# A change to a kernel

A Trainium2 kernel in raw Bass. Each change is traced through the code before it is run; then its result is given, and at the end why.

## The inputs

From the reference program:

~~~python
D_MODEL = 1024
BATCH = 1
SEQ = 256
DEPTH = 2
DEC_BATCH = 8
DEC_SEQ = 4
PAST_LEN = 1024
PAGE_SIZE = 128
N_AB = (DEPTH + 1) // 2
N_C = DEPTH // 2
MLA_HEADS = 8
Q_LORA = 384
KV_LORA = 256
NOPE_DIM = 64
ROPE_DIM = 32
QK_DIM = NOPE_DIM + ROPE_DIM
V_DIM = 64
ROPE_THETA = 10000.0
Q_BLOCK = 128
GLA_HEADS = 4
GLA_DK = 128
GLA_DV = 128
GLA_GATE_RANK = 16
GLA_TAU = 16.0
GLA_CHUNK = 64
S5_GROUP = 16
S5_GROUPS = D_MODEL // S5_GROUP
S5_STATE = 64
DT_MIN = 0.001
DT_MAX = 0.1
D_FF = 4 * D_MODEL
PLE_DIM = 256
EPS = 1e-6
IN_SPLITS = (Q_LORA, KV_LORA, ROPE_DIM, GLA_HEADS * GLA_DK, GLA_HEADS * GLA_DK,
             GLA_HEADS * GLA_DV, GLA_GATE_RANK, GLA_HEADS * GLA_DV)
IN_AB = sum(IN_SPLITS)
MIX_AB = MLA_HEADS * V_DIM + GLA_HEADS * GLA_DV
kernel_name = 'mla_gla_s5_hybrid_step'
~~~

The reference program's inputs, by name, type and shape:

~~~text
x_prompt: float32 [1, 256, 1024]
x_sample: float32 [8, 4, 1024]
cache_ckv: float32 [1, 80, 128, 256]
cache_kpe: float32 [1, 80, 128, 32]
state_gla: float32 [1, 8, 4, 128, 128]
state_s5_re: float32 [1, 8, 64, 64]
state_s5_im: float32 [1, 8, 64, 64]
page_table: int32 [8, 8]
p_prompt: float32 [2, 1, 256, 256]
p_sample: float32 [2, 8, 4, 256]
g_norm_ab: float32 [1, 1024]
w_in_ab: float32 [1, 1024, 2736]
g_qlat: float32 [1, 384]
w_uq: float32 [1, 384, 768]
g_kvlat: float32 [1, 256]
w_ukv: float32 [1, 256, 1024]
g_qh: float32 [1, 96]
g_kh: float32 [1, 96]
w_gla_a2: float32 [1, 16, 512]
b_gla_a: float32 [1, 512]
g_gla_o: float32 [1, 128]
w_out_ab: float32 [1, 1024, 1024]
g_norm_c: float32 [1, 1024]
s5_a_re: float32 [1, 64, 64]
s5_a_im: float32 [1, 64, 64]
s5_log_dt: float32 [1, 64]
s5_b_re: float32 [1, 64, 64, 16]
s5_b_im: float32 [1, 64, 64, 16]
s5_c_re: float32 [1, 64, 16, 64]
s5_c_im: float32 [1, 64, 16, 64]
s5_d: float32 [1, 1024]
w_glu: float32 [1, 1024, 2048]
g_norm_mlp: float32 [2, 1024]
w_up: float32 [2, 1024, 4096]
w_down: float32 [2, 4096, 1024]
g_norm_ple: float32 [2, 1024]
w_ple_gate: float32 [2, 1024, 1024]
w_ple_proj: float32 [2, 256, 1024]
~~~

## The kernel

This version passes the check below. Parts that the changes do not touch are left out, as marked.

~~~python
from contextlib import ExitStack
import numpy as np
import concourse.bass as bass
from concourse import mybir
F32 = mybir.dt.float32
F32R = mybir.dt.float32r
I32 = mybir.dt.int32
ALU = mybir.AluOpType
ACT = mybir.ActivationFunctionType
AX = mybir.AxisListType
P = 128
D, DB = 1024, 8
TP, NS, TS = 256, 8, 4
TN = NS * TS
T = TP + TN
H, NOPE, ROPE, VD = 8, 64, 32, 64
QK = NOPE + ROPE
QB, KB = 3, 2
# ... lines 19 to 25 stand in the diff
SB = 32
J = TP // TS + NS
JP = TP // TS
# ... lines 29 to 33 left out
UNITS = (["cq01", "cq2kv0", "kv1x"] + ["gq0", "gq1", "gk0", "gk1", "gv0", "gv1", "gr0", "gr1"]
# ... lines 35 to 38 left out
U = {n: i for i, n in enumerate(UNITS)}
# ... lines 40 to 47 left out
CONST, NCONST = lay([("ident", 128), ("tri", 128), ("tri4", 32), ("causal", 384), ("newmask", 32),
# ... lines 49 to 53 left out
AB, NAB = lay([("wuq", QB * H * QK), ("wuk", KB * 512), ("wuv", KB * 512), ("cqn", QB * T), ("ckvn", KB * T),
# ... lines 55 to 62 left out
        self.of = {}
# ... lines 64 to 68 left out
        self.of[name] = (kind, bank, n + 1, self.freed[bank], readers)
        self.order[kind] += 1
        self.freed[bank] += readers
def plan():
# ... lines 73 to 109 left out
    def pairs(lo, hi):
        for p in range(lo, hi):
            main(("ke", p, 0))
            main(("ke", p, 1))
            side(("sc", p))
# ... lines 115 to 132 left out
    pairs(13, 14)
# ... lines 134 to 136 left out
    for h in range(GH):
        main(("go", h), 2)
        pairs(14 + h, 15 + h)
        side(("oss", h))
        side(("su", h, 0))
        side(("su", h, 1))
    pairs(18, 21)
    side("mT0")
    pairs(21, 22)
    side("mB0", 2)
    pairs(22, 26)
    main("ol0")
    pairs(26, 27)
    side("oT0", 2)
    pairs(27, NP)
    side("mT1")
    side("mB1", 2)
    main("ol1")
    side("oT1", 2)
    side("oa")
    for i in range(8):
# ... lines 158 to 185 left out
def program(nc, ins, outs):
    g = plan()
    ctx = ExitStack()
    with ctx:
        sb = lambda name, n, dt=F32: ctx.enter_context(nc.sbuf_tensor(name, [P, n], dt))
        sem = lambda name: ctx.enter_context(nc.semaphore(name))
# ... lines 192 to 201 left out
        nT, pT, arena = whole["nT"], whole["pT"], whole["arena"]
# ... lines 203 to 205 left out
        const = sb("const", NCONST)
# ... lines 207 to 209 left out
        table = sb("table", NS * NPG, I32)
# ... lines 211 to 213 left out
        def view(buf, offset, size, **shape):
            v = buf[:, offset:offset + size]
            if shape:
                keys = list(shape)
                v = v.rearrange("p (" + " ".join(keys) + ") -> p " + " ".join(keys), **{k: shape[k] for k in keys})
            return v
# ... lines 220 to 225 left out
        n3 = view(nT, 0, DB * T, b=DB, t=T)
# ... lines 227 to 240 left out
        gr = ab("gr", h=GH, t=T)
        gv = ab("gv", t=3, n=512)
        S = ab("S", k=NPG, b=NS, c=32)
        ksq = ab("ksq", s=2, h=H, n=NOPE)
# ... lines 245 to 251 stand in the diff
        kpen = ab("kpen")
        ctok = ab("ctok")
        snew = ab("snew", b=NS, h=H, t=TS)
# ... lines 255 to 257 left out
        kto, pgo, So = AB["temp"][0], AB["pages"][0], AB["S"][0]
# ... lines 259 to 297 left out
        Bre, Bim = s5("Bre", s=SB, i=4, c=32), s5("Bim", s=SB, i=4, c=32)
# ... lines 299 to 311 left out
        hi_parts = [split[f"hi{i}"][:, :] for i in range(HI)]
        nhi = view(split["nhi"], 0, DB * T, b=DB, t=T)
        phi = view(split["phi"], 0, 2 * T, b=2, t=T)
        as_whole = lambda ap: ap.bitcast(F32)
        ustk = view(arena, a20, SB * J, s=SB, j=J)
        to = a20 + SB * J
        rcos, rsin, mag = (view(arena, to + SB * JP * i, SB * JP, s=SB, j=JP) for i in range(3))
        rt = [view(arena, to + SB * JP * 2 + 1024 * i, 1024) for i in range(2)]
        vs0 = to + 3 * SB * JP
        vs = view(arena, vs0, 512, r=2, s=SB, b=NS)
        fin0 = vs0 + 512
# ... lines 323 to 330 stand in the diff
        coef = s5("coef")
# ... lines 332 to 341 stand in the diff
         vmask_ready, gmix_ready, ckpe_squared, ckpe_scaled, ckpe_ready, m_ready, diag_ready, p_all, states_ready, ksum_ready, ssq_ready, kfactor_ready,
         gate_exp, h_gated, s5_exp, s5_sin, s5_lambda, s5_angle, b_power, c_power, b_copied, c_copied, pow_done, x_start, scan_ready,
         hi_ready, unit_split, n_hi, n_split, a_hi, a_split, p_hi, p_split, gate_ready, pool_step, rotation_ready, turned_back, toep_d, x_ready) = sems(
            "ones_set ga_one value_ones qbd_zero s5_zero toep_zero sq_ready n_ready cqn_ready ckvn_ready kpeg_ready kpe_squared kper_ready qh_ready kh_ready "
            "qbd_ready qpe_ready negmax_ready p_exp p_ready softplus_ready lg_ready diff_ready decay_ready gla_ready "
            "vmask_ready gmix_ready ckpe_squared ckpe_scaled ckpe_ready m_ready diag_ready p_all states_ready ksum_ready ssq_ready kfactor_ready "
            "gate_exp h_gated s5_exp s5_sin s5_lambda s5_angle b_power c_power b_copied c_copied pow_done x_start scan_ready "
            "hi_ready unit_split n_hi n_split a_hi a_split p_hi p_split gate_ready pool_step rotation_ready turned_back toep_d x_ready")
        unit_in = [sem(f"unit_in{i}") for i in range(RING)]
        s0_in = [sem(f"s0_in{i}") for i in range(2)]
# ... lines 352 to 359 stand in the diff
            kind, bank, n = g.of[name][:3]
            eng.wait_ge(main_ready if kind == "main" else side_ready, n)
            return PS[bank]
        def bank_of(name):
            return evacuated[g.of[name][1]]
        def copied(eng, name, n=None):
            _, bank, _, before, readers = g.of[name]
            eng.wait_ge(evacuated[bank], before + (readers if n is None else n))
        def unit_done(u):
            n = UNITS[u]
            last = {"cq01": "cq1", "cq2kv0": "ckv0", "kv1x": "kpe"}.get(n)
            if last is None:
                if n[:2] in ("gq", "gk", "gr"):
                    last = (n[:2], 2 * int(n[2]) + 1)
                elif n[:2] == "gv":
                    last = ("gv", int(n[2]), 2)
                elif n[:3] == "out":
                    last = ("out", 2 * int(n[3:]) + 1)
                elif n[:2] == "up":
                    last = ("up", int(n[2]), 2 * int(n[4:]) + 1)
                elif n[:4] == "down":
                    last = ("down", int(n[4]), int(n[6:]) // 2)
                elif n[:4] == "proj":
                    last = ("proj", int(n[4]), 7)
                elif n[:4] == "gate":
                    last = ("gate", int(n[4]), 2 * int(n[6:]) + 1)
# ... lines 386 to 401 stand in the diff
            for i in range(2):
                sp.dma_start(hT[:, half * i:half * i + half], ins["x"][:, half * i:half * i + half]).then_inc(x_in[i], 16)
            sp.dma_start(par[:, :], ins["param"]).then_inc(params_in, 16)
            def weights(lo, hi):
                for u in range(lo, hi):
                    if u >= RING:
                        sp.wait_ge(main_ready, unit_done(u - RING))
                    sp.dma_start(ring[u % RING][:, :], ins["stream"][u]).then_inc(unit_in[u % RING], 16)
            def page(n):
                return sp.value_load(table2[0:1, n:n + 1], min_val=0, max_val=POOL - 1)
            def page_pairs(lo, hi):
                for p in range(lo, hi):
                    if p >= 4:
                        sp.wait_ge(side_ready, g.of[("sc", p - 4)][2])
# ... lines 416 to 429 stand in the diff
            sp.dma_start(table2[0:1, :], ins["table"]).then_inc(table2_in, 16)
# ... lines 431 to 450 stand in the diff
            for i, v in enumerate((1.0 / 1024, 1.0 / 96, 1.0 / 128, 1.0)):
                pool.memset(ones[:, i * P:(i + 1) * P], v).then_inc(ones_set, 1)
            pool.memset(eps[:, :], EPS).then_inc(ones_set, 1)
            pool.memset(ga[0:32, :], 1.0).then_inc(ga_one, 1)
            pool.memset(ctok[:, 256:257], 1.0).then_inc(value_ones, 1)
            pool.memset(ab("qbd"), 0.0).then_inc(qbd_zero, 1)
# ... lines 457 to 467 stand in the diff
            pool.dma_start(lin[0:17, :], ins["lin"]).then_inc(lin_in, 16)
            pool.dma_start(pT[:, :], ins["p"][0]).then_inc(p_in0, 16)
            pool.wait_ge(ckvn_ready, 1)
            pool.dma_start(outs["ckv"], ab("ckvn")).then_inc(out_done, 16)
            copied(pool, "kpe")
            pool.dma_start(outs["kpe"], kpen[64:96, :]).then_inc(out_done, 16)
            pool.wait_ge(main_ready, g.of[("att", H - 1)][2])
            for h in range(GH + 1):
                if h >= 2:
                    copied(pool, ("su", h - 2, 0))
                    copied(pool, ("su", h - 2, 1))
                    pool.dma_start(outs["gla_s"][h - 2], s0[h % 2].rearrange("p b v -> p (b v)")).then_inc(s0_out[h % 2], 16)
                if h < GH:
                    if h >= 2:
                        pool.wait_ge(s0_out[h % 2], 16 * (h // 2))
                    pool.dma_start(s0[h % 2].rearrange("p b v -> p (b v)"), ins["s0"][h]).then_inc(s0_in[h % 2], 16)
            for h in range(GH):
                copied(pool, ("gs", h, 1))
            for h in range(GH):
                pool.dma_start(outs["gla_p"][h], st[:, h, 3]).then_inc(out_done, 16)
            copied(pool, ("su", GH - 1, 0))
            copied(pool, ("su", GH - 1, 1))
# ... lines 490 to 495 stand in the diff
                pool.wait_ge(s0_out[i], 16 * GH // 2)
            for i, n in enumerate(("b_re", "b_im")):
                pool.dma_start(arena[:, to0 + 512 * i:to0 + 512 * i + 512], ins[n]).then_inc(s5raw_in, 16)
            for i, n in enumerate(("c_re", "c_im")):
                pool.dma_start(arena[:, to0 + 1024 + 512 * i:to0 + 1536 + 512 * i], ins[n]).then_inc(s5raw_in, 16)
# ... lines 501 to 503 left out
            for i in range(8):
                pool.wait_ge(main_ready, g.of[("down", 0, i)][2])
            step = [0]
            def link(ins):
                step[0] += 1
                ins.then_inc(pool_step, 1)
# ... lines 510 to 526 left out
            while n < JP:
# ... lines 528 to 534 left out
                if n < JP:
                    squared(power[1 - at], power[at])
                at = 1 - at
            link(pool.tensor_copy(mag, bc(cf(4).unsqueeze(2), [P, SB, JP])))
# ... lines 539 to 544 stand in the diff
                if i == 0:
                    pool.wait_ge(sq_ready, 32)
                    copied(pool, ("ss", 3))
                z = zs[i % 2]
                pool.tensor_tensor(pq[0], z, bc(rcos[:, blk].unsqueeze(1), [P, 2, 4, JP]), ALU.mult)
                pool.memset(X[:, :, blk, 0:1], 0.0)
                link(pool.tensor_tensor(pq[1], z, bc(rsin[:, blk].unsqueeze(1), [P, 2, 4, JP]), ALU.mult))
                pool.tensor_tensor(X[:, 0, blk, 1:JP + 1], pq[0][:, 0], pq[1][:, 1], ALU.subtract)
                link(pool.tensor_tensor(X[:, 1, blk, 1:JP + 1], pq[0][:, 1], pq[1][:, 0], ALU.add))
                pool.tensor_copy(fin[:, :, blk], X[:, :, blk, JP]).then_inc(turned_back, 1)
            pool.wait_ge(states_ready, 1)
            pool.wait_ge(x_ready, 8)
            pool.dma_start(outs["s5_p"], arena[:, fin0:fin0 + 64]).then_inc(out_done, 16)
            pool.dma_start(outs["s5_s"], arena[:, vs0:vs0 + 512]).then_inc(out_done, 16)
            pool.dma_start(pT[:, :], ins["p"][1]).then_inc(p_in1, 16)
            pool.wait_ge(h_gated, 24)
            pool.dma_start(outs["y"], hT[:, :]).then_inc(out_done, 16)
            pool.wait_ge(out_done, 16 * (2 + GH + 2 + 1))
        @block.tensor
        def _(pe):
# ... lines 565 to 569 left out
            def ready(ins, name):
                ins.then_inc(main_ready if g.of[name][0] == "main" else side_ready, 1)
# ... lines 572 to 575 left out
            def sumsq(k):
                ps = bank(("ss", k))
                for b in range(DB):
# ... lines 579 to 582 left out
                    else:
                        mm.then_inc(sumsq_step, 1)
# ... lines 585 to 588 left out
            def project_split(name, w, col, width, rhs, wait=None, blocks=DB, last=True, first=True):
# ... lines 590 to 603 left out
            def project(name, w, col, m, width, rhs, wait=None, base=0, off=0, blocks=DB, last=True, first=True):
# ... lines 605 to 613 left out
            def norm_wait(k):
                return lambda b: pe.wait_ge(n_ready, 8 * k + b + 1)
# ... lines 616 to 646 left out
            pe.wait_ge(const_in, 16)
# ... lines 648 to 651 left out
            perm = cst("perm")
# ... lines 653 to 660 left out
            pe.wait_ge(w_in, 16)
# ... lines 662 to 714 left out
            def values(h):
# ... lines 716 to 720 left out
                lo = 64 * (h % 2)
# ... lines 722 to 726 left out
                else:
                    mm.then_inc(atto_half, 1)
            ps = bank("qa")
            pe.wait_ge(wukT_in, 16)
# ... lines 731 to 737 left out
            def pairs(lo, hi):
                for p in range(lo, hi):
                    if p == 0:
                        copied(pe, "qa")
                        pe.wait_ge(qpe_ready, 4)
                        pe.wait_ge(ckpe_ready, 4)
                    b = p // 4
                    pe.wait_ge(page_in[p % 4], 32 * (p // 4 + 1))
                    sc = bank(("sc", p))
                    pe.matmul(sc[:, 0:64], kpe[:, p // 2], qpe[:, b, 2 * (p % 2):2 * (p % 2) + 2].rearrange("p j c -> p (j c)"),
                              start=True, stop=False, skip_group_check=True)
                    for j in range(2):
                        ps = bank(("ke", p, j))
                        for k in range(KB):
                            mm = pe.matmul(ps[:, :], pages[:, p % 4, j, k], wuk[:, k], start=k == 0, stop=k == KB - 1)
                            if k == KB - 1:
                                ready(mm, ("ke", p, j))
                            mm = pe.matmul(sc[:, 32 * j:32 * j + 32], pages[:, p % 4, j, k], qabs[:, k, b], start=False,
                                           stop=j == 1 and k == KB - 1, skip_group_check=True)
                    ready(mm, ("sc", p))
# ... lines 758 to 766 left out
            pe.wait_ge(lin_in, 16)
# ... lines 768 to 793 left out
            for h in range(GH):
                copied(pe, ("ktok", h))
                for half in range(2):
                    ps = bank(("gs", h, half))
                    lo = 64 * half
# ... lines 799 to 802 left out
            for h in range(GH):
# ... lines 804 to 810 left out
                for b in range(NS):
                    lo = TP + TS * b
# ... lines 813 to 829 left out
            def rows_of_maxima(c):
                pe.wait_ge(m_ready, c + 1)
                ps = bank(f"mT{c}")
                ready(pe.transpose(ps[:, 0:P], mx[:, P * c:P * c + P], ident), f"mT{c}")
            def maxima_everywhere(c):
                pe.wait_ge(diag_ready, c + 1)
                ps = bank(f"mB{c}")
                ready(pe.matmul(ps[:, 0:P], o1, diag[:, P * c:P * c + P], start=True, stop=True), f"mB{c}")
            def weighted_values(c):
# ... lines 839 to 856 stand in the diff
                for k in range(KB):
                    mm = pe.transpose(ps[:, P * k:P * k + P], onorm[:, c, P * k:P * k + P], ident)
                ready(mm, f"oT{c}")
            pairs(18, 21)
# ... lines 861 to 871 stand in the diff
            latents_up(1)
            ps = bank("oa")
            copied(pe, "oT0")
            copied(pe, "oT1")
            for h in range(H):
                lo, co = 64 * (h % 2), TN * (h // 2)
                for k in range(KB):
                    mm = pe.matmul(ps[lo:lo + 64, co:co + TN], wuv[:, k, VD * h:VD * h + VD], olat[:, k, h].rearrange("p b t -> p (b t)"),
                                   start=h < 2 and k == 0, stop=k == KB - 1, skip_group_check=True)
            ready(mm, "oa")
            copied(pe, "oa")
            copied(pe, ("atto", 3))
            pe.wait_ge(gmix_ready, GH)
# ... lines 885 to 888 left out
            def mlp(L):
                sumsq(1 + 3 * L)
                if L == 1:
# ... lines 892 to 895 left out
                    for i in range(8):
                        for half in range(2):
                            w = split_unit(f"down{L}_{2 * i + half}")
                            project_split(("down", L, i), w, 0, P, lambda k: (a2hi[:, 16 * half + k], a2lo[:, 16 * half + k]),
                                          (lambda k: pe.wait_ge(a_split, 16 * half + k + 1)) if i == 0 else None,
# ... lines 901 to 932 left out
            def ple(L):
# ... lines 934 to 943 left out
                pe.wait_ge(p_in0, 16)
# ... lines 945 to 947 left out
                    if i % 2 == 0:
                        w = unit(f"gate{L}_{i // 2}")
                    project(("gate", L, i), w, P * (i % 2), P, 256, nk, norm_wait(2 + 3 * L) if i == 0 else None)
# ... lines 951 to 963 stand in the diff
                        blk = 2 * i + s
                        mm = pe.matmul(ps[:, (2 * s + r) * J:(2 * s + r) * J + J], bm[:, blk].rearrange("p i c -> p (i c)"), ustk[:, blk],
                                       start=s == 0 and r == 0, stop=s == 1 and r == 1, skip_group_check=True)
                ready(mm, ("v5", i))
            def outputs(i):
                ps = bank(("y5", i))
                for s in range(4):
                    pe.matmul(ps[:, s * J:s * J + J], toep[:, 4 * i + s].rearrange("p i c -> p (i c)"), ustk[:, 4 * i + s],
# ... lines 972 to 992 left out
        def _(act):
            step = [0]
            def link(ins):
                step[0] += 1
                ins.then_inc(act_step, 1)
# ... lines 998 to 1001 left out
            def square(k, b):
# ... lines 1003 to 1008 left out
                    if b >= 4:
                        act.wait_ge(sumsq_step, 7 * k + b - 3)
# ... lines 1011 to 1035 left out
            act.wait_ge(kpe_in, 16 * NS * NPG)
            act.activation(kpesq.rearrange("p g k -> p (g k)"), ab("kpe"), ACT.Square).then_inc(ckpe_squared, 1)
            for i in range(GH):
                ps = result(act, ("gr", i))
                act.activation(gr[:, i], ps[:, 0:T], ACT.Exp, scale=-1.0).then_inc(bank_of(("gr", i)), 1)
# ... lines 1041 to 1060 left out
            def squared_keys(lo, hi):
                for n in range(2 * lo, 2 * hi):
# ... lines 1063 to 1066 left out
                    act.activation(ksq[:, n % 2].rearrange("p h n -> p (h n)"), ps[:, :], ACT.Square).then_inc(bank_of(name), 1)
            for h in range(H):
# ... lines 1069 to 1075 left out
                if h >= 2:
                    if h % 2 == 0:
                        act.wait_ge(atto_half, h // 2)
                    else:
                        act.wait_ge(main_ready, g.of[("atto", (h - 2) // 2)][2])
# ... lines 1081 to 1104 left out
            for h in range(GH):
# ... lines 1106 to 1108 left out
                if h >= 2:
                    act.wait_ge(gmix_ready, h - 1)
# ... lines 1111 to 1132 left out
            def hi_unit(u):
                while parts[0] <= min(u - SPLIT, len(UNITS) - 1 - SPLIT):
                    v = parts[0]
                    parts[0] += 1
                    act.wait_ge(unit_in[(v + SPLIT) % RING], 16 * ((v + SPLIT) // RING + 1))
                    if v >= HI:
                        act.wait_ge(main_ready, unit_done(v + SPLIT - HI))
                    act.activation(hi_parts[v % HI], ring[(v + SPLIT) % RING][:, :], ACT.Copy).then_inc(hi_ready, 1)
            def n_hi_parts(wait):
                for b in range(DB):
                    wait(b)
                    act.activation(nhi[:, b], n3[:, b], ACT.Copy).then_inc(n_hi, 1)
# ... lines 1145 to 1159 left out
            act.wait_ge(params_in, 16)
            copied(act, "oa")
            act.wait_ge(out_done, 16 * (2 + GH))
# ... lines 1163 to 1171 left out
            for e in range(4):
# ... lines 1173 to 1176 left out
                for r, dst in enumerate((Bre, Bim)):
                    for half in range(2):
                        lo = 64 * half
                        act.activation(dst[lo:lo + 64, :, 3 - e, 16 * half:16 * half + 16], src[r][lo:lo + 64], ACT.Copy).then_inc(b_copied, 1)
            for e in range(5):
# ... lines 1182 to 1185 left out
                for r, dst in enumerate((Cre, Cim)):
                    for half in range(2):
                        lo = 64 * half
# ... lines 1189 to 1199 left out
            for i in range(0, 16, 2):
                ps = result(act, ("BT", i))
                act.activation(Bre[:, 2 * i:2 * i + 4].rearrange("p s i c -> p (s i c)"), ps[:, :], ACT.Copy).then_inc(bank_of(("BT", i)), 1)
            squares(2)
            rsqrt(rs[:, :], ("ss", 2))
# ... lines 1205 to 1212 stand in the diff
                act.activation(vs[:, :, 2 * i:2 * i + 2], ps[:, 0:4 * J].rearrange("p (s r j) -> p r s j", s=2, r=2)[:, :, :, JP:J],
                               ACT.Copy).then_inc(bank_of(("v5", i)), 1)
            for i in range(-3, 8):
                if i + 3 < 8:
                    sample_inputs(2 * i + 6)
                    sample_inputs(2 * i + 7)
                if i >= 0:
                    act.wait_ge(turned_back, i + 1)
# ... lines 1221 to 1233 stand in the diff
            n_hi_parts(lambda b: act.wait_ge(n_ready, 32 + b + 1))
            def a_hi_part(i):
                copied(act, ("up", 1, i))
                act.activation(a2hi[:, i], a2[:, i], ACT.Copy).then_inc(a_hi, 1)
            for i in range(FB):
                hi_unit(U["up1_0"] + i // 2 + 2)
# ... lines 1240 to 1243 left out
            act.wait_ge(p_in1, 16)
# ... lines 1245 to 1252 left out
            n_hi_parts(lambda b: act.wait_ge(n_ready, 40 + b + 1))
            gates(16, [("gate", 1, i) for i in range(8)], lambda i: U[f"gate1_{i // 2}"])
        @block.vector
        def _(dve):
            step = [0]
            V = nc.vector
            def link(ins):
                step[0] += 1
                ins.then_inc(dve_step, 1)
                dve.wait_ge(dve_step, step[0])
            def norm(k, gain):
                copied(dve, ("ss", k))
                for b in range(DB):
# ... lines 1266 to 1269 left out
                    V.scalar_tensor_tensor(o, x, gain[:, b:b + 1], r, ALU.mult, ALU.mult).then_inc(n_ready, 1)
            dve.wait_ge(params_in, 16)
# ... lines 1272 to 1278 left out
            for i in range(2):
                ps = result(dve, f"ckv{i}")
                copied(dve, f"ckv{i}", 1)
                V.tensor_scalar(ckvn[:, i], ps[:, 0:T], prm("g_kvlat")[:, i:i + 1], None, ALU.mult).then_inc(bank_of(f"ckv{i}"), 1)
            for name, n, x, done in (("cqss", QB, cqn, cqn_ready), ("ckvss", KB, ckvn, ckvn_ready)):
                copied(dve, name)
                V.tensor_tensor(x, x, bc((tA if n == QB else tB).unsqueeze(1), [P, n, T]), ALU.mult).then_inc(done, 1)
# ... lines 1286 to 1293 left out
            dve.wait_ge(const_in, 16)
# ... lines 1295 to 1307 left out
            for i in range(GH):
# ... lines 1309 to 1312 left out
                V.tensor_tensor(gr[:, i], gr[:, i], ps[:, 0:T], ALU.mult).then_inc(bank_of(("gr", i)), 1)
# ... lines 1314 to 1324 left out
            dve.wait_ge(const_in, 16)
# ... lines 1326 to 1345 left out
            for par2 in range(2):
                lo = 64 * par2
# ... lines 1348 to 1359 left out
            def key_sums(lo, hi):
                for p in range(lo, hi):
                    b, k = p // 4, 2 * (p % 4)
                    for j in range(2):
                        copied(dve, ("ke", p, j))
                        V.tensor_reduce(ssq[:, (k + j) * NS + b], ksq[:, j], AX.X, ALU.add).then_inc(ksum_ready, 1)
                    ps = result(dve, ("sc", p))
                    V.tensor_copy(S[:, k:k + 2, b], ps[:, 0:64].rearrange("p (j c) -> p j c", j=2)).then_inc(bank_of(("sc", p)), 1)
            for h in range(H):
                o = 32 * (h % 2)
                ps = result(dve, ("att", h))
                if h >= 2:
                    dve.wait_ge(side_ready, g.of[("attT", h - 2)][2])
# ... lines 1373 to 1400 left out
            for c in range(NCH):
                lo = GC * c
                V.tensor_tensor(dT[:, :, lo:lo + GC], bT[:, :, lo:lo + GC], bc(bT[:, :, lo + GC // 2 - 1:lo + GC // 2], [P, GH, GC]), ALU.subtract)
                V.tensor_tensor(kd[:, :, lo:lo + GC], bc(bT[:, :, lo + GC - 1:lo + GC], [P, GH, GC]), bT[:, :, lo:lo + GC], ALU.subtract)
            for b in range(NS):
                lo = TP + TS * b
# ... lines 1407 to 1431 left out
            for h in range(GH):
                if h >= 1:
                    dve.wait_ge(side_ready, g.of[("su", h - 1, 1)][2])
# ... lines 1435 to 1443 left out
                V.tensor_tensor(mix[:, 4 + h], ogt[:, h], gr[:, h], ALU.mult).then_inc(gmix_ready, 1)
                link(V.tensor_tensor(s0[h % 2], s0[h % 2], bc(ebl[:, h, TP + TS - 1:T:TS].unsqueeze(2), [P, NS, GD]), ALU.mult))
                for c in range(2):
                    ps = result(dve, ("su", h, c))
                    V.tensor_tensor(s0[h % 2][:, 4 * c:4 * c + 4], s0[h % 2][:, 4 * c:4 * c + 4], ps[:, :].rearrange("p (b v) -> p b v", v=GD),
                                    ALU.add).then_inc(bank_of(("su", h, c)), 1)
            def four(x, c):
                return x[:, :, 4 * c:4 * c + 4]
            def key_squares(c):
                last = ("sc", 16 * c + 15)
# ... lines 1454 to 1457 left out
                V.tensor_tensor(four(ss, c), four(ss, c), bc(four(kp, c).unsqueeze(3), [P, NPG, 4, H]), ALU.add).then_inc(ssq_ready, 1)
# ... lines 1459 to 1473 left out
            def less_maxima(c):
                ps = result(dve, f"mB{c}")
                Sc = four(S, c).rearrange("p k b c -> p k (b c)")
                V.tensor_tensor(Sc, Sc, bc(ps[:, 0:P].unsqueeze(1), [P, NPG, P]), ALU.subtract).then_inc(bank_of(f"mB{c}"), 1)
                new = ab("snew")[0:TN, P * c:P * c + P]
                V.tensor_tensor(new, new, ps[0:TN, 0:P], ALU.subtract).then_inc(bank_of(f"mB{c}"), 1)
            def over_sums(c):
                ps = result(dve, f"ol{c}")
                link(V.reciprocal(rl[:, c:c + 1], ps[:, 256:257]))
                V.tensor_scalar(onorm[:, c], ps[:, 0:256], rl[:, c:c + 1], None, ALU.mult).then_inc(bank_of(f"ol{c}"), 1)
# ... lines 1484 to 1488 left out
            key_sums(18, 19)
            key_squares(0)
            key_sums(19, 20)
            scaled_scores(0)
            key_sums(20, 21)
# ... lines 1494 to 1504 stand in the diff
            less_maxima(1)
            over_sums(1)
# ... lines 1507 to 1513 left out
            def up(L, which):
# ... lines 1515 to 1519 left out
            def lo_unit(u):
                while parts[0] <= min(u - SPLIT, len(UNITS) - 1 - SPLIT):
                    v = parts[0]
                    parts[0] += 1
                    dve.wait_ge(hi_ready, v + 1)
                    x = ring[(v + SPLIT) % RING]
                    V.tensor_tensor(lo_parts[(v + SPLIT) % RING][:, :], x[:, :], as_whole(hi_parts[v % HI]), ALU.subtract).then_inc(unit_split, 1)
            def n_lo(k, b):
                dve.wait_ge(n_hi, 8 * k + b + 1)
                V.tensor_tensor(nlo[:, b], n3[:, b], as_whole(nhi[:, b]), ALU.subtract).then_inc(n_split, 1)
            def norm_split(k, gain, use):
                copied(dve, ("ss", k))
                for b in range(DB + 1):
                    if b < DB:
                        V.scalar_tensor_tensor(n3[:, b], h3[:, b], gain[:, b:b + 1], rs[:, :], ALU.mult, ALU.mult).then_inc(n_ready, 1)
# ... lines 1535 to 1560 left out
            def s5_prepare():
# ... lines 1562 to 1604 left out
                def cmul(out, x, cr, ci, done):
# ... lines 1606 to 1611 left out
                    V.tensor_tensor(out[1], t16[0], t16[1], ALU.add).then_inc(done, 1)
                dve.wait_ge(s5raw_in, 64)
# ... lines 1614 to 1632 left out
            dve.wait_ge(toep_zero, 1)
            for i in range(8):
                ps = result(dve, ("G", i))
# ... lines 1636 to 1656 stand in the diff
                    name = ("v5", 2 * i + j)
                    ps = result(dve, name)
                    copied(dve, name, 1)
                    blk = slice(4 * i + 2 * j, 4 * i + 2 * j + 2)
                    v = ps[:, 0:4 * J].rearrange("p (s r j) -> p r s j", s=2, r=2)[:, :, :, 0:JP]
                    two = slice(2 * j, 2 * j + 2)
                    V.tensor_tensor(z[:, :, two], v, bc(rcos[:, blk].unsqueeze(1), [P, 2, 2, JP]), ALU.mult).then_inc(bank_of(name), 1)
# ... lines 1664 to 1672 left out
                for r in range(2):
                    w = V.tensor_tensor_scan(flat(zs[i % 2][:, r]), flat(mag[:, 4 * i:4 * i + 4]), flat(z[:, r]), 0.0, ALU.mult, ALU.add)
# ... lines 1675 to 1679 left out
            for i in range(12, 16):
                copied(dve, ("v5", i), 1)
            for o in range(2):
# ... lines 1683 to 1691 stand in the diff
            for i in range(FB + 1):
                up_split(i)
            dve.wait_ge(p_hi, 1)
            V.tensor_tensor(plo, p3, as_whole(phi), ALU.subtract).then_inc(p_split, 1)
            for i in range(8):
                lo_unit(U["down1_0"] + 2 * i + 3)
                add_to_h([("down", 1, i)], i)
            norm_split(5, prm("g_ple1"), 2)
            gated(16, [("proj", 1, i) for i in range(8)], [("gate", 1, i) for i in range(8)], unit_of=lambda i: U[f"gate1_{i // 2}"])
def constants():
# ... lines 1702 to 1714 left out
    half = ROPE // 2
    perm = np.zeros((P, P))
# ... lines 1717 to 1734 left out
def arrays(a):
# ... lines 1736 to 1746 left out
    cq, ckv, kpe, gq, gk, gv, ga, gr = (win[:, at[i]:at[i + 1]] for i in range(8))
# ... lines 1748 to 1807 left out
def kernel(**inputs):
# ... lines 1809 to 1812 left out
    ins = {k: nc.dram_tensor(f"in_{k}", v.shape, mybir.dt.from_np(v.dtype), kind="ExternalInput").ap() for k, v in data.items()}
# ... lines 1814 to 1817 left out
    def tokens(m, b):
        return m.reshape(-1, b, T).transpose(2, 1, 0).reshape(T, -1)
    y, ckv, kpe = tokens(got["y"], DB), tokens(got["ckv"], KB), got["kpe"].T
# ... lines 1821 to 1827 left out
~~~

## The check

Each version is built for the chip and then run in the instruction-level simulator with its race detector on. The run must end, and the outputs must be finite and agree with the reference within bounds. A version can fail by a data race, a semaphore race, a deadlock, NaN or inf, wrong values, a read of memory that it has not written, or a refusal by the build. The simulator fills memory that was never written with NaN and refuses most reads of bytes that still belong to an earlier tile.

## Change 1, to the kernel above

~~~diff
--- before.py
+++ after.py
@@ -19,7 +19,7 @@
 PAGE, NPG, POOL = 128, 8, 80
 NG = NS * NPG // 4
 NP = NS * NPG // 2
-SLOTS = 23
+SLOTS = 34
 GH, GD, GC = 4, 128, 64
 NCH = TP // GC
 FB = 32
@@ -245,7 +245,8 @@
         ssq = ab("ssq", n=NS * NPG, h=H)
         qabs = ab("qabs", k=KB, b=NS, c=32)
         pages = ab("pages", s=4, j=2, k=KB, n=PAGE)
-        cpages = view(arena, AB["temp"][0], SLOTS * 257, s=SLOTS, n=257)
+        cpages = view(arena, AB["gr"][0], SLOTS * 257, s=SLOTS, n=257)
+        assert AB["gr"][0] + SLOTS * 257 <= AB["ksq"][0]
         kpe = ab("kpe", g=NG, k=PAGE)
         qbd = ab("qbd", b=NS, k=4, c=8)
         ga = ab("ga")
@@ -323,8 +324,9 @@
         fin = view(arena, fin0, 64, r=2, s=SB)
         X = view(arena, b0, 2 * SB * 128, r=2, s=SB, j=128)
         x0v = view(pT, 0, 512, r=2, s=SB, b=NS)
-        zq = [view(nT, 512 * i, 512, r=2, s=4, j=JP) for i in range(2)]
-        zs = [view(nT, 1024 + 512 * i, 512, r=2, s=4, j=JP) for i in range(2)]
+        zq = [view(nT, DB * T // 2 + 512 * i, 512, r=2, s=4, j=JP) for i in range(2)]
+        zs = [view(const, CONST["perm"][0] + 512 * i, 512, r=2, s=4, j=JP) for i in range(2)]
+        assert CONST["perm"][0] + 1024 <= CONST["page4"][0]
         zt = view(tmp, 0, 512, r=2, s=4, j=JP)
         pq = [view(sq, 512 * i, 512, r=2, s=4, j=JP) for i in range(2)]
         xt = view(sq, 0, 1024, o=2, r=2, s=SB, b=NS)
@@ -332,10 +334,8 @@
         cf = lambda i: coef[:, 32 * i:32 * (i + 1)]
         def sems(names):
             return [sem(n) for n in names.split()]
-        (const_in, params_in, w_in, lin_in, p_in0, p_in1, kpe_in, table_in, wukT_in, s5raw_in, x0_in, stack_in,
-         unstack_in, out_done) = sems("const_in params_in w_in lin_in p_in0 p_in1 kpe_in table_in wukT_in s5raw_in x0_in "
-                                      "stack_in unstack_in out_done")
-        main_ready, side_ready, sumsq_step, atto_half, cpage_used = sems("main_ready side_ready sumsq_step atto_half cpage_used")
+        (const_in, params_in, w_in, lin_in, p_in0, p_in1, kpe_in, table_in, wukT_in, s5raw_in, x0_in, out_done) = sems("const_in params_in w_in lin_in p_in0 p_in1 kpe_in table_in wukT_in s5raw_in x0_in  out_done")
+        main_ready, side_ready, sumsq_step, atto_half = sems("main_ready side_ready sumsq_step atto_half")
         dve_step, act_step = sems("dve_step act_step")
         (ones_set, ga_one, value_ones, qbd_zero, s5_zero, toep_zero, sq_ready, n_ready, cqn_ready, ckvn_ready, kpeg_ready, kpe_squared, kper_ready, qh_ready, kh_ready,
          qbd_ready, qpe_ready, negmax_ready, p_exp, p_ready, softplus_ready, lg_ready, diff_ready, decay_ready, gla_ready,
@@ -352,8 +352,9 @@
         s0_out = [sem(f"s0_out{i}") for i in range(2)]
         page_in = [sem(f"page_in{i}") for i in range(4)]
         x_in = [sem(f"x_in{i}") for i in range(2)]
+        stack_in, unstack_in = ([sem(f"{n}_in{i}") for i in range(2)] for n in ("stack", "unstack"))
         table2_in = sem("table2_in")
-        cpage_in = [sem(f"cpage_in{i}") for i in range(SLOTS)]
+        values_in = [sem(f"values_in{i}") for i in range(2)]
         evacuated = [sem(f"evacuated{i}") for i in range(8)]
         block = ctx.enter_context(nc.Block())
         def result(eng, name):
@@ -386,16 +387,27 @@
                 else:
                     last = ("glu_g", int(n[3:]))
             return g.of[last][2]
-        def stack(eng, tokens):
+        def value_pages(eng, page, which):
+            for n in which:
+                if n >= SLOTS:
+                    eng.wait_ge(main_ready, g.of["ol0"][2])
+                eng.dma_start(cpages[:, n % SLOTS, 0:256], ins["ckv"][bass.ds(page(n), 1)].rearrange("o p n -> (o p) n")).then_inc(values_in[n // 32], 16)
+        def stacked(i, q, half):
+            return (ustk[32 * i:32 * i + 32].rearrange("p (b q) j -> p b q j", q=4)[:, 4 * half:4 * half + 4, q],
+                    n3[32 * q:32 * q + 32, 4 * half:4 * half + 4, i * J:(i + 1) * J])
+        def stack(eng, tokens, half):
+            eng.wait_ge(n_ready, 28 + 4 * half)
             for i in tokens:
                 for q in range(4):
-                    eng.dma_start(ustk[32 * i:32 * i + 32].rearrange("p (b q) j -> p b q j", q=4)[:, :, q],
-                                  n3[32 * q:32 * q + 32, :, i * J:(i + 1) * J]).then_inc(stack_in, 16)
-        def unstack(eng, tokens):
+                    to, frm = stacked(i, q, half)
+                    eng.dma_start(to, frm).then_inc(stack_in[half], 16)
+        def unstack(eng, tokens, half):
+            for i in range(4 * half, 4 * half + 4):
+                copied(eng, ("y5", i))
             for i in tokens:
                 for q in range(4):
-                    eng.dma_start(n3[32 * q:32 * q + 32, :, i * J:(i + 1) * J],
-                                  ustk[32 * i:32 * i + 32].rearrange("p (b q) j -> p b q j", q=4)[:, :, q]).then_inc(unstack_in, 16)
+                    frm, to = stacked(i, q, half)
+                    eng.dma_start(to, frm).then_inc(unstack_in[half], 16)
         @block.sync
         def _(sp):
             half = DB * T // 2
@@ -416,14 +428,6 @@
                     for j in range(2):
                         sp.dma_start(pages[:, p % 4, j].rearrange("p k n -> p (k n)"),
                                      ins["ckvT"][bass.ds(page(2 * p + j), 1)].rearrange("o p n -> (o p) n")).then_inc(page_in[p % 4], 16)
-            def value_pages(lo, hi):
-                for n in range(lo, hi):
-                    m = n - SLOTS
-                    if m >= 0:
-                        sp.wait_ge(cpage_used, m + 1 if m < 31 else m)
-                    if m >= 31:
-                        sp.wait_ge(main_ready, g.of["ol0"][2])
-                    sp.dma_start(cpages[:, n % SLOTS, 0:256], ins["ckv"][bass.ds(page(n), 1)].rearrange("o p n -> (o p) n")).then_inc(cpage_in[n % SLOTS], 16)
             first = U["up0_0"] + 1
             weights(0, RING)
             sp.dma_start(const[:, :], ins["const"]).then_inc(const_in, 16)
@@ -431,20 +435,13 @@
             weights(RING, first)
             sp.wait_ge(table2_in, 16)
             sp.wait_ge(main_ready, g.of["kpss"][2])
-            page_pairs(0, 22)
-            sp.wait_ge(gmix_ready, GH)
-            copied(sp, ("su", GH - 1, 1))
-            value_pages(0, SLOTS)
-            page_pairs(22, 30)
-            value_pages(SLOTS, 32)
-            page_pairs(30, NP)
-            value_pages(32, NS * NPG)
+            page_pairs(0, NP)
+            value_pages(sp, page, range(SLOTS + 1, NS * NPG, 2))
             weights(first, U["glu4"] + 1)
-            sp.wait_ge(n_ready, 32)
-            stack(sp, range(2))
-            for i in range(8):
-                copied(sp, ("y5", i))
-            unstack(sp, range(2))
+            for half in range(2):
+                stack(sp, range(2), half)
+            unstack(sp, range(4), 0)
+            unstack(sp, range(2), 1)
             weights(U["glu4"] + 1, len(UNITS))
         @block.gpsimd
         def _(pool):
@@ -457,11 +454,11 @@
             pool.memset(ab("qpe"), 0.0).then_inc(qbd_zero, 1)
             pool.dma_start(table[0:1, :], ins["table"]).then_inc(table_in, 16)
             pool.wait_ge(table_in, 16)
-            def page(b, k):
-                return pool.value_load(table[0:1, b * NPG + k:b * NPG + k + 1], min_val=0, max_val=POOL - 1)
+            def page(n):
+                return pool.value_load(table[0:1, n:n + 1], min_val=0, max_val=POOL - 1)
             for i in range(NG):
                 for j in range(4):
-                    pg = page(i // 2, 4 * (i % 2) + j)
+                    pg = page(4 * i + j)
                     pool.dma_start(kpe[32 * j:32 * j + 32, i, :], ins["kpeT"][bass.ds(pg, 1)].rearrange("o p k -> (o p) k")).then_inc(kpe_in, 16)
             pool.dma_start(arena[:, 0:AB["cqn"][0]], ins["wu"]).then_inc(w_in, 16)
             pool.dma_start(arena[:, So + 1024:So + 2048], ins["wukT"]).then_inc(wukT_in, 16)
@@ -490,6 +487,7 @@
             pool.dma_start(outs["gla_s"][GH - 1], s0[(GH - 1) % 2].rearrange("p b v -> p (b v)")).then_inc(s0_out[(GH - 1) % 2], 16)
             pool.wait_ge(gmix_ready, GH)
             pool.memset(cpages[:, :, 256:257], 1.0).then_inc(value_ones, 1)
+            value_pages(pool, page, list(range(SLOTS)) + list(range(SLOTS, NS * NPG, 2)))
             copied(pool, "oa")
             pool.wait_ge(out_done, 16 * (2 + GH))
             for i in range(2):
@@ -539,6 +537,8 @@
             pool.memset(mag[:, :, 0:1], 0.0).then_inc(rotation_ready, 1)
             pool.wait_ge(main_ready, g.of[("proj", 0, 7)][2])
             pool.dma_start(pT[:, 0:512], ins["x0"]).then_inc(x0_in, 16)
+            for half in range(2):
+                stack(pool, range(3, 4), half)
             for i in range(8):
                 blk = slice(4 * i, 4 * i + 4)
                 pool.wait_ge(scan_ready, i + 1)
@@ -839,18 +839,15 @@
                 pe.wait_ge(p_all, 2 * c + 2)
                 copied(pe, "ctok")
                 pe.wait_ge(value_ones, 2)
+                pe.wait_ge(values_in[c], 16 * 32)
                 ps = bank(f"ol{c}")
                 pe.matmul(ps[:, 0:257], snf[0:TN, P * c:P * c + P], ctok[0:TN, :], start=True, stop=False, skip_group_check=True)
                 for n in range(32 * c, 32 * c + 32):
-                    pe.wait_ge(cpage_in[n % SLOTS], 16 * (n // SLOTS + 1))
                     b, kk = n // NPG, n % NPG
                     at = 32 * (b - 4 * c)
                     last = n == 32 * c + 31
                     mm = pe.matmul(ps[at:at + 32, 0:257], S[:, kk, b], cpages[:, n % SLOTS], start=False, stop=last, skip_group_check=True)
-                    if last:
-                        ready(mm, f"ol{c}")
-                    else:
-                        mm.then_inc(cpage_used, 1)
+                ready(mm, f"ol{c}")
             def latents_up(c):
                 copied(pe, f"ol{c}")
                 ps = bank(f"oT{c}")
@@ -861,11 +858,11 @@
             rows_of_maxima(0)
             pairs(21, 22)
             maxima_everywhere(0)
-            pairs(22, 26)
+            pairs(22, 27)
             weighted_values(0)
-            pairs(26, 27)
+            pairs(27, 28)
             latents_up(0)
-            pairs(27, NP)
+            pairs(28, NP)
             rows_of_maxima(1)
             maxima_everywhere(1)
             weighted_values(1)
@@ -951,13 +948,13 @@
             mlp(0)
             ple(0)
             sumsq(3)
-            pe.wait_ge(stack_in, 256)
             for i in range(16):
                 copied(pe, ("BT", i))
             for i in range(8):
                 copied(pe, ("G", i))
             pe.wait_ge(toep_d, 1)
             def inputs(i):
+                pe.wait_ge(stack_in[i // 8], 256)
                 ps = bank(("v5", i))
                 for s in range(2):
                     for r, bm in enumerate((Bre, Bim)):
@@ -1205,8 +1202,8 @@
             gates(0, [("gate", 0, i) for i in range(8)])
             squares(3)
             rsqrt(rs[:, :], ("ss", 3))
-            act.wait_ge(n_ready, 32)
-            stack(act, range(2, 4))
+            for half in range(2):
+                stack(act, range(2, 3), half)
             act.wait_ge(x0_in, 16)
             def sample_inputs(i):
                 ps = result(act, ("v5", i))
@@ -1221,13 +1218,11 @@
                     act.activation(X[:, :, 4 * i:4 * i + 4, JP:J], x0v[:, :, 4 * i:4 * i + 4], ACT.Copy).then_inc(x_ready, 1)
                     ps = result(act, ("y5", i))
                     act.activation(ustk[:, 4 * i:4 * i + 4], ps[:, 0:4 * J].rearrange("p (s j) -> p s j", s=4), ACT.Gelu_apprx_tanh).then_inc(bank_of(("y5", i)), 1)
-            for i in range(8):
-                copied(act, ("y5", i))
-            unstack(act, range(2, 4))
+            unstack(act, range(2, 4), 1)
             table_with_exp_and_ln()
+            hi_unit(U["glu0"])
+            n_hi_parts(lambda b: act.wait_ge(unstack_in[b // 4], 256))
             hi_unit(U["glu2"])
-            act.wait_ge(unstack_in, 256)
-            n_hi_parts(lambda b: None)
             gates(8, [("glu_g", i) for i in range(8)], lambda i: U[f"glu{i}"])
             squares(4)
             rsqrt(rs[:, :], ("ss", 4))
@@ -1494,11 +1489,11 @@
             maxima(0)
             key_sums(21, 22)
             less_maxima(0)
-            key_sums(22, 26)
+            key_sums(22, 27)
             over_sums(0)
-            key_sums(26, 27)
+            key_sums(27, 28)
             latents(0)
-            key_sums(27, NP)
+            key_sums(28, NP)
             key_squares(1)
             scaled_scores(1)
             maxima(1)
@@ -1636,21 +1631,21 @@
                 for k in (0, 1):
                     V.tensor_copy(toep[32 * k:32 * k + 32, 4 * i:4 * i + 4, k:4], ps[0:32, :].rearrange("p (s i c) -> p s i c", s=4, i=4)[:, :, 0:4 - k]
                                   ).then_inc(bank_of(("G", i)), 1)
+            for i in range(1, 16, 2):
+                ps = result(dve, ("BT", i))
+                V.tensor_copy(Bim[:, 2 * i - 2:2 * i + 2].rearrange("p s i c -> p (s i c)"), ps[:, :]).then_inc(bank_of(("BT", i)), 1)
             for i in range(8):
                 copied(dve, ("G", i))
             for s in range(SB):
                 t = toep[:, s].rearrange("p i c -> p (i c)")
                 w = V.scalar_tensor_tensor(t, cst("ident"), prm("s5_d")[:, s:s + 1], t, ALU.mult, ALU.add)
             w.then_inc(toep_d, 1)
-            for i in range(1, 16, 2):
-                ps = result(dve, ("BT", i))
-                V.tensor_copy(Bim[:, 2 * i - 2:2 * i + 2].rearrange("p s i c -> p (s i c)"), ps[:, :]).then_inc(bank_of(("BT", i)), 1)
             add_to_h([("down", 0, i) for i in range(8)])
             norm(2, prm("g_ple0"))
             gated(0, [("proj", 0, i) for i in range(8)], [("gate", 0, i) for i in range(8)])
             norm(3, prm("g_c"))
             dve.wait_ge(rotation_ready, 1)
-            dve.wait_ge(stack_in, 256)
+            dve.wait_ge(stack_in[1], 256)
             for i in range(8):
                 z = zq[i % 2]
                 for j in range(2):
@@ -1683,9 +1678,10 @@
                 link(V.tensor_tensor(xt[:, o], x0v, bc(M[:, o].unsqueeze(3), [P, 2, SB, NS]), ALU.mult))
             link(V.tensor_tensor(vs, vs, xt[:, :, 0], ALU.add))
             V.tensor_tensor(vs, vs, xt[:, :, 1], ALU.add).then_inc(states_ready, 1)
-            lo_unit(U["glu2"])
+            lo_unit(U["glu0"])
             for b in range(DB):
                 n_lo(0, b)
+            lo_unit(U["glu2"])
             gated(8, [("glu_a", i) for i in range(8)], [("glu_g", i) for i in range(8)], permuted=True, unit_of=lambda i: U[f"glu{i}"])
             norm_split(4, prm("g_mlp1"), 1)
             dve.wait_ge(out_done, 16 * (2 + GH + 2))
~~~

### Trace

1. Hunks in order.
- SLOTS goes from 23 to 34. `cpages` moves from `AB["temp"]` to `AB["gr"]`, with an assert against `AB["ksq"]`.
- `zq` moves in nT; `zs` moves to const from `perm` on.
- `cpage_used` and `cpage_in[]` go. `values_in[2]` comes in; `stack_in` and `unstack_in` become pairs.
- `value_pages` becomes a helper for any queue; `stack` and `unstack` now take a half.
- Sync: all page pairs run first, then odd value pages 35..63, then stacks and unstacks by half.
- Pool: `page(n)` is flat; it loads value pages 0..33, then 34, 36, .., 62; it stacks token 3.
- PE: `weighted_values` waits once on `values_in[c]`; `ol0` moves behind pair 26 and `oT0` behind pair 27; `inputs` waits per half.
- ACT: stacks token 2, unstacks half 1, reorders glu work.
- DVE: `key_sums` splits move to 27 and 28; Bim copies precede toep_d; glu lo work is reordered.
- No hunk touches `plan()`.

2. Do the counts of `values_in` add up? Pages 0..31 all come from Pool: 32 x 16 = 512 on `values_in[0]`. Pages 32, 33 and 34..62 even come from Pool (2 + 15), and 35..63 odd from sync (15): 32 x 16 = 512 on `values_in[1]`. `pe.wait_ge(values_in[c], 16 * 32)` is the full sum each time, so no partial completion can satisfy it.

3. Slots: n = 34 maps to slot 0, n = 62 to 28, n = 63 to 29. Slots 32 and 33 hold pages 32 and 33. `ol0` reads slots 0..31, so every page from 34 on overwrites a slot that `ol0` reads. The only guard is `if n >= SLOTS: eng.wait_ge(main_ready, g.of["ol0"][2])`. The old per-slot `cpage_used` waits are gone.

4. Does that value mean that `ol0` has finished? `g.of[name]` stores n + 1, the position of the name in `plan()`'s order of its kind. The printed plan has `pairs(22, 26)`, `main("ol0")`, `pairs(26, 27)`, `side("oT0", 2)`, `pairs(27, NP)`. Call ol0's number M. Then ke(26,0) is M + 1 and ke(26,1) is M + 2.

5. The PE now runs `pairs(22, 27)` and then `weighted_values(0)`. `ready` adds 1 to `main_ready` in issue order. After ke(25,1) the value is M - 1. ke(26,0) makes it M, ke(26,1) M + 1, and `ol0` M + 2. So the wait for M opens when ke(26,0) completes, before any matmul of `ol0` is issued. Line `ready(mm, f"ol{c}")` does not restore the numbering. Part of `bank()`'s body is left out, but the printed `ready` does a plain increment.

6. Who acts on that early value? Pool, after issuing pages 0..33, waits for M at n = 34 and then issues a DMA into slot 0. The PE reads slot 0 in `ol0` as `cpages[:, n % SLOTS]` for n = 0. The remaining waits printed on the PE are `p_all`, `ctok`, `value_ones` and `values_in[0]`; none makes Pool wait for those reads. Page 36 goes to slot 2, and so on to page 62 in slot 28, all unordered against the reads.

7. There is a second pair of accesses. Pool does not wait for page 0 to land before issuing page 34 into the same slot 0. In the planned numbering, `ol0` having finished would imply `values_in[0]` at 512. With the early release nothing orders the two writes; the Trainium skill's DMA page says that two DMAs on one queue are not ordered without waiting for the first's semaphore.

8. Does sync suffer the same? Its pages 35.. follow `page_pairs(0, NP)`, whose p = 31 waits for sc(27). In the plan sc(26), oT0, sc(27) are k, k + 1, k + 2. The PE issues sc(26), sc(27), oT0, so k + 2 is reached only at oT0, which is after `ol0`. Sync is ordered by that chance; Pool has no such link.

9. Could the shifted numbers deadlock first? ACT waits for M + 1 for ke(26,0), met by ke(26,1), and for M + 2 for ke(26,1), met by `ol0`. `ol0` needs `p_all` of half 0. ACT's order is unchanged; in the old PE order ke(26) was emitted only after `ol0`, so ACT must already have served half 0's exponentials before squaring pair 26. DVE's `key_sums(26)` then waits for ACT, after `ol0`; half 0's `less_maxima(0)` precedes it. Sc(27) on DVE waits for k + 2, given by `oT0`, whose `copied(pe, "ol0")` needs only `over_sums(0)`, which stands before `key_sums(27, 28)`. No cycle appears.

10. Does DVE read `ol0` early? `result(dve, "ol0")` waits for M, which is early, but `key_sums(26)` had to pass `copied(dve, ("ke", 26, 1))`, whose ACT square waited for M + 2. The PSUM read is therefore ordered.

11. The new `cpages` place: Pool's `wait_ge(gmix_ready, GH)` stands before the ones memset and the page loads, closing gr's last read in `gmix`; the earlier su waits close gv's readers. The rest of the arena layout up to `ksq` is left out, beyond its assert.

12. Stacks: half 0 waits for `n_ready` 28, half 1 for 32; sync two tokens, ACT one, Pool one give 4 x 4 x 16 = 256 per half, matching `stack_in[i // 8]`. Unstack half 0: sync 4 tokens, 256; half 1: sync 2 and ACT 2, 256. Both match. glu0's split stays ahead of `n_hi_parts` on ACT and of `n_lo` on DVE, and those of glu1 and glu2 move behind, on both engines alike.

13. Weighing: the early release at M is fixed by the program order, not by timing. Pool's DMA into slots 0, 2, .. 28 and the reads by `ol0` have no ordering on any schedule. Wrong values would follow from it, yet the unordered access is met first. The race detector is expected to report a data race on `cpages`.

Verdict before the run: it fails with a data race (chance of passing: 5 in 100).

### Result

The version failed with a data race.

~~~text
RaceCondition: Single-core race (core 0)
WRITE(arena) without proper synchronization with prior op READ(arena) which is PE instruction #738, but this WRITE is only synchronized with PE instructions through #731. The current op is SDMA packets on SWDGE queue 0 (qPoolDynamic) engines 0,1,2,3,4,5,6,7,8,9,10,11,12,13,14,15 (#117 on engine 0).
Prior Instruction I-4472 :  PE Matmult out=[dt.float32@ps3_set:[[512, 32], [1, 257]]] in=[dt.float32@arena_set+12704:[[32737, 128], [1, 257]], dt.float32@arena_set+25632:[[32737, 128], [1, 32]]] start_tensor_calc=False stop_tensor_calc=False tile_size=(128, 32) tile_position=(0, 0) 
Current Instruction I-2883 :  PL DMACopy out=[dt.float32@arena_set+12704:[[32737, 128], [1, 256]], R64[Pool_bcreg0_lo:Pool_bcreg0_hi]] in=[dt.float32@in_ckv_set:R[Pool_tmp_2881][[256, 128], [1, 256]], R64[Pool_bcreg0_lo:Pool_bcreg0_hi]] queue=qPoolDynamic mode=Copy oob_is_err=True cce_op=AluOpType.bypass single_packet=False ant_dge_precooked=False  update:S[values_in1]+=16
~~~

## Trying a fix

Steps 4 to 6 found it: PE instruction #738 is slot 0's read in `ol0`, while the qPoolDynamic page write is synchronized only through PE #731, because `g.of["ol0"][2]` still precedes `ke(26, ...)`. `plan()` must follow the moved `weighted_values(0)` and `latents_up(0)`.

~~~diff
--- before.py
+++ after.py
@@ -145,9 +145,9 @@
     pairs(21, 22)
     side("mB0", 2)
-    pairs(22, 26)
+    pairs(22, 27)
     main("ol0")
-    pairs(26, 27)
+    pairs(27, 28)
     side("oT0", 2)
-    pairs(27, NP)
+    pairs(28, NP)
     side("mT1")
     side("mB1", 2)
~~~

With `ol0` planned behind pair 26 and `oT0` behind pair 27, the counts name the instructions that PE issues, so both queues refill a slot only after `ol0`. DVE already reads in that order. Bank assignments shift with the plan, but the evacuation counts shift too. The remaining risk is a later fault in the stacks, in `zs` over `const`, or in left-out code; the printed counts and waits make that less likely. Chance of passing: 83 in 100.

The patched version stopped with an error in the simulator.

~~~text
RuntimeError: Attempt to update semaphore #203 values_in1 but it's being used by a software dma
~~~

### A second try, on top of the first

The race message is gone: the first cause held, and a fault that it hid now shows. The simulator refuses an update of `values_in1` because a software DMA is using it. The change gives `values_in[1]` to two kinds of queue: Pool's software DMAs bring pages 32, 33 and the even 34..62, 17 in all; sync brings the odd 35..63, 15. The sums were right, but the owner must be one kind. `stack_in[half]` has the same slip: sync and ACT add 3 x 4 x 16 = 192, Pool 64. `unstack_in` is sync and ACT only. The repair needs separate semaphores and a wait on each: PE waits for 272 and 240 before `ol1`; PE and DVE wait for 192 and 64. Moving pages or tokens between queues would undo the change's sharing.

~~~diff
--- before.py
+++ after.py
@@ -355,5 +355,6 @@
         stack_in, unstack_in = ([sem(f"{n}_in{i}") for i in range(2)] for n in ("stack", "unstack"))
         table2_in = sem("table2_in")
-        values_in = [sem(f"values_in{i}") for i in range(2)]
+        values_in = [sem(f"values_in{i}") for i in range(3)]
+        pool_stack_in = [sem(f"pool_stack_in{i}") for i in range(2)]
         evacuated = [sem(f"evacuated{i}") for i in range(8)]
         block = ctx.enter_context(nc.Block())
@@ -388,18 +389,18 @@
                     last = ("glu_g", int(n[3:]))
             return g.of[last][2]
-        def value_pages(eng, page, which):
+        def value_pages(eng, page, which, other=0):
             for n in which:
                 if n >= SLOTS:
                     eng.wait_ge(main_ready, g.of["ol0"][2])
-                eng.dma_start(cpages[:, n % SLOTS, 0:256], ins["ckv"][bass.ds(page(n), 1)].rearrange("o p n -> (o p) n")).then_inc(values_in[n // 32], 16)
+                eng.dma_start(cpages[:, n % SLOTS, 0:256], ins["ckv"][bass.ds(page(n), 1)].rearrange("o p n -> (o p) n")).then_inc(values_in[n // 32 + other], 16)
         def stacked(i, q, half):
             return (ustk[32 * i:32 * i + 32].rearrange("p (b q) j -> p b q j", q=4)[:, 4 * half:4 * half + 4, q],
                     n3[32 * q:32 * q + 32, 4 * half:4 * half + 4, i * J:(i + 1) * J])
-        def stack(eng, tokens, half):
+        def stack(eng, tokens, half, done=stack_in):
             eng.wait_ge(n_ready, 28 + 4 * half)
             for i in tokens:
                 for q in range(4):
                     to, frm = stacked(i, q, half)
-                    eng.dma_start(to, frm).then_inc(stack_in[half], 16)
+                    eng.dma_start(to, frm).then_inc(done[half], 16)
         def unstack(eng, tokens, half):
             for i in range(4 * half, 4 * half + 4):
@@ -437,5 +438,5 @@
             sp.wait_ge(main_ready, g.of["kpss"][2])
             page_pairs(0, NP)
-            value_pages(sp, page, range(SLOTS + 1, NS * NPG, 2))
+            value_pages(sp, page, range(SLOTS + 1, NS * NPG, 2), 1)
             weights(first, U["glu4"] + 1)
             for half in range(2):
@@ -539,5 +540,5 @@
             pool.dma_start(pT[:, 0:512], ins["x0"]).then_inc(x0_in, 16)
             for half in range(2):
-                stack(pool, range(3, 4), half)
+                stack(pool, range(3, 4), half, pool_stack_in)
             for i in range(8):
                 blk = slice(4 * i, 4 * i + 4)
@@ -840,5 +841,7 @@
                 copied(pe, "ctok")
                 pe.wait_ge(value_ones, 2)
-                pe.wait_ge(values_in[c], 16 * 32)
+                pe.wait_ge(values_in[c], 16 * (32, 17)[c])
+                if c == 1:
+                    pe.wait_ge(values_in[2], 16 * 15)
                 ps = bank(f"ol{c}")
                 pe.matmul(ps[:, 0:257], snf[0:TN, P * c:P * c + P], ctok[0:TN, :], start=True, stop=False, skip_group_check=True)
@@ -955,5 +958,6 @@
             pe.wait_ge(toep_d, 1)
             def inputs(i):
-                pe.wait_ge(stack_in[i // 8], 256)
+                pe.wait_ge(stack_in[i // 8], 192)
+                pe.wait_ge(pool_stack_in[i // 8], 64)
                 ps = bank(("v5", i))
                 for s in range(2):
@@ -1646,5 +1650,6 @@
             norm(3, prm("g_c"))
             dve.wait_ge(rotation_ready, 1)
-            dve.wait_ge(stack_in[1], 256)
+            dve.wait_ge(stack_in[1], 192)
+            dve.wait_ge(pool_stack_in[1], 64)
             for i in range(8):
                 z = zq[i % 2]
~~~

Pool's software DMAs no longer share a semaphore with sync or ACT, and each wait is for the full sum of its semaphore, so all 64 pages and all 16 copies per half still land before their readers start. Three semaphores are added where the change had removed more. The run stopped in the pages, so the stacks, `zs` in `const` and the glu reordering may still hide a fault; their printed waits hold together. Chance of passing: 80 in 100.

The patched version passed the check.

The last run bears out both causes: renumbering removed the race, and separate semaphores removed the refusal. The `stack_in` split was not tested alone, so its need is unproven; the patched version was not run on a chip. The renumbering cures the race; the split removes the sharing that the simulator refuses, at the cost of three more semaphores and their waits, and moves no page or token to another queue. Moving `weighted_values(0)` back would undo the reordering.

## Why change 1 failed

The rule that decides the race comes from the code: `ready` counts in issue order, so a wait on a name means that its instruction has completed only where its number in `plan()` is not below its place in that order. Before the change the two orders agreed, and `cpage_used`, joined by the wait for `ol0` from m = 31 on, guarded each slot. A chip can be harmed by the early release: the DMA may land before the matmul, which then multiplies by another page.

The second rule comes from the simulator's refusal: a semaphore in use by Pool's software DMAs may not also be updated by the DMAs of sync or ACT, even where each wait is for the full sum. Before the change only sync updated `cpage_in[]`, and only sync and ACT updated `stack_in`. The refusal shows no harm to a chip. The Trainium skill's DMA page has 16 increments mark completion for either kind of DMA, and its advice is to dedicate a semaphore.

The trace in hindsight. Steps 4 and 5 decided the race. Step 7's second pair, page 34 against page 0 in one slot, is closed in the patched version: there the planned number of `ol0` implies `ol0`, which waits for `values_in[0]`; no run reported that pair.

Steps 2 and 12 named the queues and added up the counts, but did not ask whether Pool's software DMAs may share a semaphore with the DMAs of sync or ACT. The second run stopped on that for `values_in[1]`; for `stack_in` no message was shown, since it was split before the run got through.

Steps 8 to 10 argue about the old numbering, and the first run stopped before it could test them. Step 9's absence of a cycle leans on left-out `bank()` and ACT lines. Step 11 leans on left-out readers of the arena; the passing run supports the new place of `cpages` without printing them.

To carry over. When work is moved in the issue order of an engine whose semaphore is waited on by numbers taken from a separate plan, renumber the plan's entries along the new order and recheck every wait on a moved name or on a name that it passed, above all where a change also removes finer waits. When DMAs are spread over more queues, check who updates each semaphore as well as its sum: give Pool's software DMAs semaphores of their own.
